# A change to a kernel

A Trainium2 kernel in Tile. Each change is traced through the code before it is run; then its result is given, and at the end why.

## The inputs

From the reference program:

~~~python
D_MODEL = 1024
BATCH = 1
SEQ = 512
DEPTH = 2
N_META = 16
CHUNK = 128
PAD_FRONT = (-N_META) % CHUNK
RET_HEADS = 4
RET_QK_DIM = D_MODEL // 8
RET_V_DIM = 2 * RET_QK_DIM
RET_QK_W = RET_HEADS * RET_QK_DIM
RET_V_W = RET_HEADS * RET_V_DIM
CONV_CH = D_MODEL
CONV_WIDTH = 31
MIX_IN_EVEN = 2 * RET_QK_W + 2 * RET_V_W + 2 * CONV_CH
MIX_OUT_EVEN = RET_V_W + CONV_CH
RET_DECAY_OFFSET = 5.0
ROPE_BASE = 10000.0
SB_HEADS = 16
SB_HEAD_DIM = D_MODEL // SB_HEADS
D_FF = 4 * D_MODEL
EPS = 1e-6
N_EVEN = (DEPTH + 1) // 2
N_ODD = DEPTH // 2
kernel_name = "hybrid_retention_conformer_stickbreaking_trunk"
_first_inputs = setup_inputs
_drawn_inputs = setup_inputs
def setup_inputs(seed: int = 0) -> dict:
    key = jax.random.key(seed)
    ks = jax.random.split(key, 17)
    nrm = lambda kk, shape, s: jax.random.normal(kk, shape, jnp.float32) * s
    return {
        "x": nrm(ks[0], (BATCH, SEQ, D_MODEL), 1.0),
        "meta": nrm(ks[1], (N_META, D_MODEL), 1.0),
        "norm_mix_g": 1.0 + nrm(ks[2], (DEPTH, D_MODEL), 0.02),
        "norm_mlp_g": 1.0 + nrm(ks[3], (DEPTH, D_MODEL), 0.02),
        "even_w_in": nrm(ks[4], (N_EVEN, D_MODEL, MIX_IN_EVEN), D_MODEL ** -0.5),
        "even_ret_gn_g": 1.0 + nrm(ks[5], (N_EVEN, RET_HEADS, RET_V_DIM), 0.02),
        "even_conv_w": nrm(ks[6], (N_EVEN, CONV_WIDTH, CONV_CH), CONV_WIDTH ** -0.5),
        "even_conv_b": nrm(ks[7], (N_EVEN, CONV_CH), 0.01),
        "even_conv_ln_g": 1.0 + nrm(ks[8], (N_EVEN, CONV_CH), 0.02),
        "even_conv_ln_b": nrm(ks[9], (N_EVEN, CONV_CH), 0.01),
        "even_w_out": nrm(ks[10], (N_EVEN, MIX_OUT_EVEN, D_MODEL), MIX_OUT_EVEN ** -0.5),
        "odd_w_qkv": nrm(ks[11], (N_ODD, D_MODEL, 3 * D_MODEL), D_MODEL ** -0.5),
        "odd_q_norm_g": 1.0 + nrm(ks[12], (N_ODD, SB_HEAD_DIM), 0.02),
        "odd_k_norm_g": 1.0 + nrm(ks[13], (N_ODD, SB_HEAD_DIM), 0.02),
        "odd_w_o": nrm(ks[14], (N_ODD, D_MODEL, D_MODEL), D_MODEL ** -0.5),
        "mlp_w1": nrm(ks[15], (DEPTH, D_MODEL, D_FF), D_MODEL ** -0.5),
        "mlp_w2": nrm(ks[16], (DEPTH, D_FF, D_MODEL), D_FF ** -0.5),
    }
def setup_inputs(seed=0):
    import zlib
    import numpy as np
    out = dict(_first_inputs(seed))
    spreads = {}
    factors = {'norm_mlp_g': 2.674,
     'even_ret_gn_g': 6.556,
     'even_conv_b': 6.871,
     'even_conv_ln_g': 5.792,
     'even_conv_ln_b': 8.0,
     'odd_q_norm_g': 8.0,
     'odd_k_norm_g': 8.0}
    for name, (base, spread) in spreads.items():
        noise = np.random.default_rng([zlib.crc32(name.encode()), seed]).standard_normal(out[name].shape)
        drawn = base * np.exp(spread * noise) if base else spread * noise
        out[name] = __import__('jax').numpy.asarray(drawn.astype(out[name].dtype))
    for name, factor in factors.items():
        out[name] = (out[name] * factor).astype(out[name].dtype)
    return out
def setup_inputs(seed=0):
    import zlib
    import numpy as np
    out = dict(_drawn_inputs(seed))
    spreads = {}
    factors = {'even_ret_gn_g': 32.522,
     'even_conv_ln_g': 33.714,
     'even_conv_ln_b': 47.635,
     'odd_q_norm_g': 200.0,
     'odd_k_norm_g': 200.0,
     'norm_mlp_g': 2.932,
     'odd_w_qkv': 4.457,
     'odd_w_o': 4.507}
    for name, (base, spread) in spreads.items():
        noise = np.random.default_rng([zlib.crc32(name.encode()), seed]).standard_normal(out[name].shape)
        drawn = base * np.exp(spread * noise) if base else spread * noise
        out[name] = __import__('jax').numpy.asarray(drawn.astype(out[name].dtype))
    for name, factor in factors.items():
        out[name] = (out[name] * factor).astype(out[name].dtype)
    return out
~~~

## The kernel

This version passes the check below.

~~~python
import math
from contextlib import ExitStack
import numpy as np
import concourse.bass as bass
import concourse.tile as tile
from concourse import mybir
from concourse._compat import with_exitstack
F32 = mybir.dt.float32
F32R = mybir.dt.float32r
BF16 = mybir.dt.bfloat16
AF = mybir.ActivationFunctionType
ALU = mybir.AluOpType
PSUM = bass.MemoryType.PSUM
P = 128
SEQ = 512
NMETA = 16
T = SEQ + NMETA
HT = T // 2
D = 1024
NK = D // P
DFF = 4 * D
TAPS = 31
EPS = 1e-6
RH = 4
SBH = 16
PC_NORM = 0
PC_QN = PC_NORM + 4 * NK
PC_KN = PC_QN + 1
PC_CONVW = PC_KN + 1
PC_CONVB = PC_CONVW + NK * TAPS
PC_LNG = PC_CONVB + NK
PC_LNB = PC_LNG + NK
PC_GN = PC_LNB + NK
NPC = PC_GN + NK
CC_ID = 0
CC_ONE = CC_ID + P
CC_BLK = CC_ONE + P
CC_CAUS = CC_BLK + P
CC_COS = CC_CAUS + P
CC_SIN = CC_COS + T
CC_MASK = CC_SIN + T
CC_KDEC = CC_MASK + RH * P
CC_S = CC_KDEC + RH
CC_S2 = CC_S + RH
NCC = CC_S2 + RH
RET_LOGG = [math.log1p(-(2.0 ** (-5.0 - h))) for h in range(RH)]
RET_GC = [math.exp(P * lg) for lg in RET_LOGG]
DBG = None
KA = 6
def unit_order():
    units = []
    for j in range(NK):
        units += [("w_in", 0, 4096 + j * P), ("w_in", 0, 3072 + j * P)]
    for h in range(RH):
        units += [("w_in", 0, 512 + h * P), ("w_in", 0, h * P)]
        units += [("w_in", 0, 1024 + h * 256 + e * P) for e in range(2)]
        units += [("w_in", 0, 2048 + h * 256 + e * P) for e in range(2)]
    for part in range(2):
        units += [("w_out", part * D, m * P) for m in range(NK)]
    units += mlp_units(0)
    for p in range(8):
        units += [("w_qkv", 0, 2 * D + p * P), ("w_qkv", 0, D + p * P), ("w_qkv", 0, p * P)]
    units += [("w_oa", 0, m * P) for m in range(NK)]
    units += [("w_ob", KA * P, m * P) for m in range(0, NK, NK // (NK - KA))]
    units += mlp_units(1)
    return units
MLP_STEPS = [(1, 0), (1, 1), (2, 0), (1, 2), (2, 1), (1, 3), (2, 2), (2, 3)]
def mlp_units(layer):
    units = []
    for which, c in MLP_STEPS:
        for m in range(NK):
            if which == 1:
                units.append((f"w1_{layer}", 0, c * D + m * P))
            else:
                units.append((f"w2_{layer}", c * D, m * P))
    return units
@with_exitstack
def trunk(ctx, tc, xT, wts, par, con, out):
    nc = tc.nc
    pool = lambda name, **kw: ctx.enter_context(tc.tile_pool(name=name, **kw))
    cp = pool("const", bufs=1)
    wp = pool("wts", bufs=2)
    sp = pool("small", bufs=2)
    act = pool("act", bufs=1)
    def psums():
        st = ExitStack()
        return (st, st.enter_context(tc.tile_pool(name="pmm", bufs=2, space=PSUM)),
                st.enter_context(tc.tile_pool(name="pax", bufs=3, space=PSUM)),
                st.enter_context(tc.tile_pool(name="pst", bufs=1, space=PSUM)))
    psum, pmm, pax, pst = psums()
    ca = cp.tile([P, CC_COS], F32, name="ca")
    nc.scalar.dma_start(ca, con[:, :CC_COS])
    pt = cp.tile([P, PC_CONVW], F32, name="pt")
    nc.scalar.dma_start(pt, par[:, :PC_CONVW])
    ident = ca[:, CC_ID:CC_ID + P]
    ones = ca[:, CC_ONE:CC_ONE + P]
    col = lambda c: pt[:, c:c + 1]
    mcol = lambda c: ptm[:, c - PC_CONVW:c - PC_CONVW + 1]
    h = [act.tile([P, T], F32, name=f"h{m}") for m in range(NK)]
    for m in range(NK):
        nc.sync.dma_start(h[m], xT[m])
    state = {"unit": 0}
    order = unit_order()
    WB = 3
    def weights(what):
        u = state["unit"]
        assert order[u][0] == what, (order[u], what)
        state["unit"] = u + 1
        raw = wp.tile([P, NK, P], F32, tag="raw", name=f"raw{u}", bufs=3)
        nc.sync.dma_start(raw, wts[u])
        hi = wp.tile([P, NK, P], F32R, tag="whi", name=f"whi{u}", bufs=2)
        lo = wp.tile([P, NK, P], F32R, tag="wlo", name=f"wlo{u}", bufs=2)
        nc.scalar.copy(hi, raw)
        eng = nc.gpsimd if what == "w_in" else nc.vector
        eng.tensor_tensor(lo, raw, hi.bitcast(F32), ALU.subtract)
        return hi, lo
    def two(ap):
        return ap.rearrange("p (a b) -> p a b", a=2)
    def gemm(what, x, n, ks=range(NK)):
        hi, lo = weights(what)
        ps = pmm.tile([P, 2, 512], F32, tag="mm", name=f"mm{state['unit']}")
        halves = [(0, HT), (1, HT)] if n == T else [(0, SEQ)]
        w = HT if n == T else SEQ
        last = len(ks) - 1
        for i, k in enumerate(ks):
            xh, xl = x[k]
            for t, (a, b) in enumerate(((hi, xh), (hi, xl), (lo, xh))):
                for hf, _ in halves:
                    nc.tensor.matmul(
                        ps[:, hf, :w], a[:, k, :], b[:, hf * w:hf * w + w],
                        start=(i == 0 and t == 0), stop=(i == last and t == 2),
                    )
        return ps[:, :, :HT] if n == T else ps[:, 0, :SEQ]
    def v2(ap, n):
        return two(ap) if n == T else ap
    def new_set(pl, tag, name):
        return [
            (pl.tile([P, T], F32R, tag=f"{tag}h{k}", name=f"{name}h{k}"),
             pl.tile([P, T], F32R, tag=f"{tag}l{k}", name=f"{name}l{k}"))
            for k in range(NK)
        ]
    def split(dst, src, n):
        nc.scalar.copy(dst[0][:, :n], src)
        nc.vector.tensor_tensor(dst[1][:, :n], src, dst[0][:, :n].bitcast(F32), ALU.subtract)
    def split_g(dst, src, g, n):
        nc.scalar.activation(dst[0][:, :n], src, AF.Copy, scale=g)
        nc.vector.scalar_tensor_tensor(
            dst[1][:, :n], src, g, dst[0][:, :n].bitcast(F32), ALU.mult, ALU.subtract)
    class Sum:
        def __init__(self, name, n):
            self.acc, self.name, self.n, self.i = None, name, n, 0
        def add(self, src):
            if self.acc is None:
                self.acc = src
                return
            new = sp.tile([P, T], F32, tag="sum", name=f"{self.name}s{self.i}")
            self.i += 1
            nc.gpsimd.tensor_tensor(new[:, :self.n], self.acc, src, ALU.add)
            self.acc = new[:, :self.n]
        def total(self, dst, scale, bias=0.0):
            w = HT if self.n == T else SEQ
            for hf in range(self.n // w):
                sl = slice(hf * w, hf * w + w)
                ps = pst.tile([P, 512], F32, tag="st", name=f"{self.name}ps{hf}")[:, :w]
                nc.tensor.matmul(ps, ones, self.acc[:, sl], start=True, stop=True)
                nc.vector.tensor_scalar(dst[:, sl], ps, scale, bias, ALU.mult, ALU.add)
    def square(src, n, name):
        sq = sp.tile([P, T], F32, tag="sq", name=name)
        nc.scalar.square(sq[:, :n], src) if hasattr(nc.scalar, "square") else nc.scalar.activation(sq[:, :n], src, AF.Square)
        return sq[:, :n]
    def rsqrt(dst, xv, shape, name, pl=None, tag="rs"):
        full = [P, shape[1]] if shape[1] < SEQ else [P, T]
        y0 = dst
        t = (pl or sp).tile(full, F32, tag=f"{tag}t", name=f"{name}t", bufs=1)[:, :shape[1]]
        nc.scalar.activation(y0, xv, AF.Abs_reciprocal_sqrt)
        nc.scalar.activation(t, y0, AF.Square)
        nc.vector.scalar_tensor_tensor(t, t, -0.5, xv, ALU.mult, ALU.mult)
        nc.vector.scalar_tensor_tensor(dst, t, 1.5, y0, ALU.add, ALU.mult)
    def rstd(sums, name, scaled=False, pl=None):
        n = sums.n
        xv = sp.tile([P, T], F32, tag="xv", name=f"{name}xv", bufs=1)
        sums.total(xv, 1.0 / D, EPS)
        rb = (pl or sp).tile([P, T], F32, tag="rb", name=f"{name}rb", bufs=1)
        rsqrt(rb[:, :n], xv[:, :n], [P, n], name)
        if scaled:
            nc.vector.tensor_scalar(xv[:, :n], xv[:, :n], EPS, None, ALU.mult)
            return rb, xv
        return rb
    poolA = ExitStack()
    actA = poolA.enter_context(tc.tile_pool(name="actA", bufs=1))
    mix = ExitStack()
    mp = mix.enter_context(tc.tile_pool(name="mix", bufs=1))
    mp2 = mix.enter_context(tc.tile_pool(name="mix2", bufs=2))
    ctm = mp.tile([P, NCC - CC_COS], F32, name="ctm")
    nc.scalar.dma_start(ctm, con[:, CC_COS:])
    ptm = mp.tile([P, NPC - PC_CONVW], F32, name="ptm")
    nc.scalar.dma_start(ptm, par[:, PC_CONVW:])
    ct = lambda c, n=1: ctm[:, c - CC_COS:c - CC_COS + n]
    setA = new_set(actA, "A", "xn")
    s = Sum("n0", T)
    for m in range(NK):
        split_g(setA[m], h[m], col(PC_NORM + m), T)
        s.add(square(h[m], T, f"n0q{m}"))
    rb0 = rstd(s, "n0")
    HW = T + TAPS - 1
    hdn = [mp.tile([P, HW], F32, name=f"hdn{j}") for j in range(NK)]
    def conv(j):
        acc = [mp2.tile([P, T], F32, tag=f"acc{e}", name=f"acc{j}_{e}", bufs=1) for e in range(2)]
        tap = lambda s: mcol(PC_CONVW + j * TAPS + TAPS - 1 - s)
        nc.vector.tensor_scalar(acc[0], hdn[j][:, 0:T], tap(0), mcol(PC_CONVB + j), ALU.mult, ALU.add)
        nc.vector.tensor_scalar(acc[1], hdn[j][:, 1:1 + T], tap(1), None, ALU.mult)
        for s in range(2, TAPS):
            a = acc[s % 2]
            nc.vector.scalar_tensor_tensor(a, hdn[j][:, s:s + T], tap(s), a, ALU.mult, ALU.add)
        nc.vector.tensor_tensor(hdn[j][:, :T], acc[0], acc[1], ALU.add)
        ysum.add(hdn[j][:, :T])
    ysum = Sum("ys", T)
    BIG = 20000
    def background(f, *a):
        keep = tc.cur_priority
        tc.cur_priority = state.setdefault("bg", keep + BIG)
        f(*a)
        state["bg"] = tc.cur_priority
        tc.cur_priority = keep
    def normed(ps, name):
        t = mp2.tile([P, T], F32, tag="xnf", name=name)
        nc.vector.tensor_tensor(two(t), ps, two(rb0), ALU.mult)
        return t
    for j in range(NK):
        nc.gpsimd.memset(hdn[j][:, T:], 0.0)
        t = normed(gemm("w_in", setA, T), f"gt{j}")
        sg = mp2.tile([P, T], F32, tag="sg", name=f"sg{j}")
        nc.scalar.activation(sg, t, AF.Sigmoid)
        nc.gpsimd.tensor_tensor(sg, sg, rb0, ALU.mult)
        pa = gemm("w_in", setA, T)
        nc.vector.tensor_tensor(two(hdn[j][:, :T]), pa, two(sg), ALU.mult)
        background(conv, j)
    setB = new_set(act, "B", "og")
    cos, sin = ct(CC_COS, T), ct(CC_SIN, T)
    for t in (cos, sin):
        nc.gpsimd.tensor_tensor(t, t, rb0, ALU.mult)
    CH = [(512, 16), (384, P), (256, P), (128, P), (0, P)]
    def rotary(ps, name):
        xs = mp2.tile([P, T], F32, tag="rox", name=f"{name}x")
        r = mp2.tile([P, T], F32, tag=name[0] + "r", name=f"{name}r")
        nc.scalar.copy(two(xs[0:64, :]), ps[64:128])
        nc.scalar.copy(two(xs[64:128, :]), ps[0:64])
        nc.vector.tensor_tensor(two(r), ps, two(cos), ALU.mult)
        nc.gpsimd.tensor_tensor(xs, xs, sin, ALU.mult)
        nc.gpsimd.tensor_tensor(r, r, xs, ALU.add)
        return r
    def retention(hd):
        kr = rotary(gemm("w_in", setA, T), f"k{hd}")
        qr = rotary(gemm("w_in", setA, T), f"q{hd}")
        vt = []
        for e in range(2):
            pv = gemm("w_in", setA, T)
            v = mp2.tile([P, T], F32, tag=f"vT{e}", name=f"vT{hd}_{e}", bufs=1)
            nc.vector.tensor_tensor(two(v), pv, two(rb0), ALU.mult)
            vt.append(v)
        gs = []
        for e in range(2):
            t = normed(gemm("w_in", setA, T), f"rgt{hd}_{e}")
            sg = mp2.tile([P, T], F32, tag="sg", name=f"rsg{hd}_{e}")
            nc.scalar.activation(sg, t, AF.Sigmoid)
            g = mp2.tile([P, T], F32, tag=f"gs{e}", name=f"gs{hd}_{e}", bufs=1)
            nc.vector.scalar_tensor_tensor(g, t, mcol(PC_GN + 2 * hd + e), sg, ALU.mult, ALU.mult)
            gs.append(g)
        kdec = ct(CC_KDEC + hd)
        mask = ct(CC_MASK + hd * P, P)
        mv = mp2.tile([P, 5, 2], F32, tag="mv", name=f"mv{hd}", bufs=1)
        nc.gpsimd.memset(mv, 1.0)
        os_ = []
        Pst = None
        for c, (c0, n) in enumerate(CH):
            cs = slice(c0, c0 + n)
            pv = pax.tile([P, 512], F32, tag="ax", name=f"pv{hd}_{c}")
            for e in range(2):
                nc.tensor.transpose(pv[:n, e * P:(e + 1) * P], vt[e][:, cs], ident)
            nc.tensor.transpose(pv[:n, 2 * P:3 * P], kr[:, cs], ident)
            vk = mp2.tile([P, 2 * P], F32, tag="vk", name=f"vk{hd}_{c}")
            nc.scalar.copy(vk[:n], pv[:n, :2 * P])
            kt = mp2.tile([P, P], F32, tag="kt", name=f"kt{hd}_{c}")
            nc.scalar.activation(kt[:n], pv[:n, 2 * P:3 * P], AF.Copy, scale=kdec[:n])
            po = pax.tile([P, 512], F32, tag="ax", name=f"po{hd}_{c}")
            nc.tensor.matmul(po[:n, 256:256 + n], kr[:, cs], qr[:, cs], start=True, stop=True)
            st = mp2.tile([P, P], F32, tag="st", name=f"st{hd}_{c}")
            nc.vector.tensor_tensor(st[:n, :n], po[:n, 256:256 + n], mask[:n, :n], ALU.mult)
            nc.tensor.matmul(po[:n, :256], st[:n, :n], vk[:n], start=True, stop=Pst is None)
            if Pst is not None:
                nc.tensor.matmul(po[:n, :256], qr[:, cs], Pst, start=False, stop=True)
            bs = mp2.tile([P, 6], F32, tag="bs", name=f"bs{hd}_{c}")
            nc.vector.bn_stats(bs[:n], po[:n, :256])
            nc.vector.bn_aggr(mv[:n, c, :], bs[:n])
            o = mp2.tile([P, 256], F32, tag=f"o{c}", name=f"o{hd}_{c}", bufs=1)
            nc.scalar.copy(o[:n], po[:n, :256])
            os_.append(o)
            if c < 4:
                pk = pax.tile([P, 512], F32, tag="ax", name=f"pk{hd}_{c}")
                nc.tensor.matmul(pk[:, :256], kt[:n], vk[:n], start=True, stop=True)
                new = mp2.tile([P, 256], F32, tag="P", name=f"P{hd}_{c}")
                if Pst is None:
                    nc.vector.tensor_copy(new, pk[:, :256])
                else:
                    nc.vector.scalar_tensor_tensor(new, Pst, RET_GC[hd], pk[:, :256], ALU.mult, ALU.add)
                Pst = new
        sc = ct(CC_S + hd)
        sc2 = ct(CC_S2 + hd)
        xv = mp2.tile([P, 5], F32, tag="gxv", name=f"gxv{hd}")
        nc.vector.tensor_scalar(xv, mv[:, :, 1], sc2, EPS, ALU.mult, ALU.add)
        rs = mp2.tile([P, 5], F32, tag="grs", name=f"grs{hd}")
        rsqrt(rs, xv, [P, 5], f"gn{hd}", mp2, "gn")
        nc.vector.tensor_scalar(rs, rs, sc, None, ALU.mult)
        for c, (c0, n) in enumerate(CH):
            nc.vector.tensor_scalar(os_[c][:n], os_[c][:n], mv[:n, c, 0:1], rs[:n, c:c + 1], ALU.subtract, ALU.mult)
        for e in range(2):
            es = slice(e * P, (e + 1) * P)
            pt_ = pax.tile([P, 512], F32, tag="ax", name=f"pt{hd}_{e}")
            px_ = pax.tile([P, 512], F32, tag="ax", name=f"px{hd}_{e}")
            for c, (c0, n) in enumerate(CH):
                d = px_[:, :NMETA] if c == 0 else pt_[:, c0:c0 + P]
                nc.tensor.transpose(d, os_[c][:n, es], ident[:n, :n])
            og = mp2.tile([P, T], F32, tag="xnf", name=f"og{hd}_{e}")
            nc.vector.tensor_tensor(og[:, :SEQ], pt_, gs[e][:, :SEQ], ALU.mult)
            nc.vector.tensor_tensor(og[:, SEQ:], px_[:, :NMETA], gs[e][:, SEQ:], ALU.mult)
            split(setB[2 * hd + e], og, T)
    def conv_norm():
        mu = mp2.tile([P, T], F32, tag="mu", name="mu", bufs=1)
        ysum.total(mu, 1.0 / D)
        s = Sum("ln", T)
        for j in range(NK):
            y = hdn[j][:, :T]
            nc.vector.tensor_tensor(y, y, mu, ALU.subtract)
            s.add(square(y, T, f"lnq{j}"))
        return rstd(s, "ln", pl=mp2)
    for hd in range(RH):
        if hd == RH - 1:
            rl = conv_norm()
        retention(hd)
    for m in range(NK):
        ps = gemm("w_out", setB, T)
        nc.vector.tensor_tensor(two(h[m]), ps, two(h[m]), ALU.add)
    setC = new_set(actA, "A", "cv")
    for j in range(NK):
        y = hdn[j][:, :T]
        sg = mp2.tile([P, T], F32, tag="sg", name=f"lsg{j}")
        tt = mp2.tile([P, T], F32, tag="xnf", name=f"ltt{j}")
        nc.vector.tensor_tensor(y, y, rl, ALU.mult)
        nc.scalar.activation(sg, y, AF.Sigmoid, scale=mcol(PC_LNG + j), bias=mcol(PC_LNB + j))
        nc.gpsimd.tensor_scalar(tt, y, mcol(PC_LNG + j), mcol(PC_LNB + j), ALU.mult, ALU.add)
        nc.vector.tensor_tensor(tt, tt, sg, ALU.mult)
        split(setC[j], tt, T)
    def residual(what, x, n, norm=None, xset=None, name="", keep=True):
        s = Sum(name, n) if norm is not None else None
        for m in range(NK):
            ps = gemm(what, x, n)
            nc.vector.tensor_tensor(v2(h[m][:, :n], n), ps, v2(h[m][:, :n], n), ALU.add)
            if norm is not None:
                split_g(xset[m], h[m][:, :n], col(PC_NORM + norm * NK + m), n)
                s.add(square(h[m][:, :n], n, f"{name}q{m}"))
        return s
    setD = new_set(act, "B", "x1")
    s = residual("w_out", setC, T, 2, setD, "n1")
    mix.close()
    if DBG:
        DBG("h_mix0", h)
    def mlp(layer, x, s, n, mine, after):
        rb = rstd(s, f"m{layer}")
        with tc.tile_pool(name=f"mlp{layer}", bufs=1) as pl, tc.tile_pool(name=f"mlpt{layer}", bufs=2) as pt2:
            hid = {}
            res = None
            for which, c in MLP_STEPS:
                if which == 1:
                    hid[c] = new_set(*(mine if c % 2 == 0 else (pl, "C")), f"hid{layer}{c}")
                    for m in range(NK):
                        ps = gemm(f"w1_{layer}", x, n)
                        r = pt2.tile([P, T], F32, tag="r", name=f"r{layer}{c}{m}")[:, :n]
                        q = pt2.tile([P, T], F32, tag="q", name=f"q{layer}{c}{m}")[:, :n]
                        nc.vector.scalar_tensor_tensor(v2(r, n), ps, 0.0, v2(rb[:, :n], n), ALU.max, ALU.mult)
                        dh, dl = hid[c][m]
                        nc.scalar.activation(dh[:, :n], r, AF.Square)
                        nc.scalar.activation(q, r, AF.Square)
                        nc.vector.tensor_tensor(dl[:, :n], q, dh[:, :n].bitcast(F32), ALU.subtract)
                elif c < 3:
                    residual(f"w2_{layer}", hid[c], n)
                else:
                    res = after(hid[c])
        return res
    setE = None
    def after0(x):
        nonlocal setE
        setE = new_set(act, "B", "x2")
        return residual("w2_0", x, T, 1, setE, "n2")
    s = mlp(0, setD, s, T, (actA, "A"), after0)
    if DBG:
        DBG("h_l0", h)
    rb, e2 = rstd(s, "n2", True)
    poolA.close()
    psum.close()
    att = ExitStack()
    ap1 = att.enter_context(tc.tile_pool(name="att1", bufs=1))
    ap2 = att.enter_context(tc.tile_pool(name="att2", bufs=2))
    attp = ExitStack()
    pqk = attp.enter_context(tc.tile_pool(name="pqk", bufs=3, space=PSUM))
    pat = attp.enter_context(tc.tile_pool(name="pat", bufs=4, space=PSUM))
    NQ, MW = 4, 32
    zero = ap1.tile([P, 1], F32, name="zero")
    nc.gpsimd.memset(zero, 0.0)
    blk = ca[:, CC_BLK:CC_BLK + P]
    caus = ap1.tile([P, P], BF16, name="caus")
    nc.vector.tensor_copy(caus, ca[:, CC_CAUS:CC_CAUS + P])
    idb = ap1.tile([P, P], BF16, name="idb")
    nc.vector.tensor_copy(idb, ident)
    Eb = [ap1.tile([P, T - P * q], F32, name=f"E{q}") for q in range(NQ)]
    for q in range(NQ):
        nc.gpsimd.memset(Eb[q][:, 0:1], 1.0)
    Wm = [ap1.tile([P, NQ, 2, MW], F32, name=f"Wm{b}") for b in range(2)]
    vT = ap1.tile([P, T + MW], F32, name="vT")
    nc.gpsimd.memset(vT[:, T:], 0.0)
    KQ = [256, 256, 384, 512]
    wTh = [ap1.tile([P, KQ[k]], F32R, name=f"wTh{k}") for k in range(4)]
    wTl = [ap1.tile([P, KQ[k]], F32R, name=f"wTl{k}") for k in range(4)]
    mTh = ap1.tile([P, SEQ], F32R, name="mTh")
    mTl = ap1.tile([P, SEQ], F32R, name="mTl")
    vm = [ap1.tile([P, 2, 2, 64], F32R, name=f"vm{b}") for b in range(2)]
    for t in (wTh[0][:, P:], wTl[0][:, P:], mTh, mTl, vm[0], vm[1]):
        nc.gpsimd.memset(t.bitcast(F32), 0.0)
    for t in Wm:
        nc.gpsimd.memset(t, 0.0)
    oT = [ap1.tile([P, SEQ], F32, name=f"oT{p}") for p in range(8)]
    def gemm_parts(what, x, n, ks=range(NK), w=None):
        hi, lo, at = w or (*weights(what), 0)
        state["part"] = state.get("part", 0) + 1
        width = HT if n == T else SEQ
        parts = []
        for hf in range(n // width):
            ps = pqk.tile([P, 512], F32, tag="qk", name=f"qk{state['part']}_{hf}")
            parts.append((slice(hf * width, hf * width + width), ps[:, :width]))
        for i, k in enumerate(ks):
            xh, xl = x[k]
            for t, (a, b) in enumerate(((hi, xh), (hi, xl), (lo, xh))):
                for sl, ps in parts:
                    nc.tensor.matmul(ps, a[:, at + i, :], b[:, sl], start=(i == 0 and t == 0), stop=(i == len(ks) - 1 and t == 2))
        return parts
    def bank(name, tag="at", bufs=None):
        return pat.tile([P, 512], F32, tag=tag, name=name, bufs=bufs)
    pe = bank("pe2", "qs", 1)
    for q in range(NQ):
        nc.tensor.matmul(pe[:, q:q + 1], s.acc[:, q * P:(q + 1) * P], ones[:, 0:1], start=True, stop=True)
    e2t = ap1.tile([P, NQ, 2], F32, name="e2t")
    for a in range(2):
        nc.vector.tensor_scalar(e2t[:, :, a], pe[:, :NQ], EPS / D, EPS * EPS, ALU.mult, ALU.add)
    def queries(p):
        (_, ps), = gemm_parts("w_qkv", setE, SEQ)
        raw = sp.tile([P, T], F32, tag="sum", name=f"qraw{p}")[:, :SEQ]
        nc.scalar.copy(raw, ps)
        hl = ap1.tile([P, 2, SEQ], F32R, tag="qhl", name=f"qhl{p}")
        nc.scalar.activation(hl[:, 0], raw, AF.Copy, scale=col(PC_QN))
        nc.vector.scalar_tensor_tensor(hl[:, 1], raw, col(PC_QN), hl[:, 0].bitcast(F32), ALU.mult, ALU.subtract)
        pq = bank(f"pq{p}", "qs", 1)
        for q in range(NQ):
            nc.tensor.transpose(pq[:, q * P:(q + 1) * P], raw[:, q * P:(q + 1) * P], ident)
        sq = sp.tile([P, T], F32, tag="sq", name=f"qsq{p}")[:, :SEQ]
        nc.scalar.activation(sq, pq, AF.Square)
        xv = ap2.tile([P, NQ, 2], F32, tag="qxv", name=f"qxv{p}")
        nc.vector.tensor_reduce(xv, sq.rearrange("p (q a d) -> p q a d", q=NQ, a=2), mybir.AxisListType.X, ALU.add)
        nc.vector.scalar_tensor_tensor(xv, xv, 1.0 / 64, e2t, ALU.mult, ALU.add)
        y = ap2.tile([P, NQ, 2], F32, tag="qy", name=f"qy{p}")
        t = ap2.tile([P, NQ, 2], F32, tag="qt", name=f"qt{p}")
        nc.scalar.activation(y, xv, AF.Abs_reciprocal_sqrt)
        nc.vector.tensor_tensor(t, y, y, ALU.mult)
        nc.vector.scalar_tensor_tensor(t, t, -0.5, xv, ALU.mult, ALU.mult)
        nc.vector.scalar_tensor_tensor(y, t, 1.5, y, ALU.add, ALU.mult)
        ys = ap2.tile([P, 2, NQ, 2], F32, tag="qs", name=f"qs{p}")
        nc.vector.tensor_scalar(ys[:, 0], y, -0.125, None, ALU.mult)
        nc.vector.tensor_scalar(ys[:, 1], y, 0.125, None, ALU.mult)
        return hl, ys
    def keys(p):
        raw = sp.tile([P, T], F32, tag="sum", name=f"kraw{p}")
        xv = ap1.tile([P, T], F32, tag="hxv", name=f"kxv{p}")
        sq = sp.tile([P, T], F32, tag="sq", name=f"ksq{p}")
        parts = gemm_parts("w_qkv", setE, T)
        for sl, ps in parts:
            nc.scalar.copy(raw[:, sl], ps)
        nc.gpsimd.tensor_tensor(sq, raw, raw, ALU.mult)
        for sl, ps in parts:
            pq = bank(f"pk{p}{sl.start}", "qs", 1)[:, :HT]
            nc.tensor.matmul(pq, blk, sq[:, sl], start=True, stop=True)
            nc.vector.scalar_tensor_tensor(xv[:, sl], pq, 1.0 / 64, e2[:, sl], ALU.mult, ALU.add)
        y = ap1.tile([P, T], F32, tag="hy", name=f"ky{p}")
        rsqrt(y, xv, [P, T], f"k{p}")
        nc.vector.scalar_tensor_tensor(y, raw, col(PC_KN), y, ALU.mult, ALU.mult)
        hl = ap1.tile([P, 2, T], F32R, tag="khl", name=f"khl{p}")
        nc.scalar.copy(hl[:, 0], y)
        nc.vector.tensor_tensor(hl[:, 1], y, hl[:, 0].bitcast(F32), ALU.subtract)
        return hl
    def pair_qkv(p):
        for sl, ps in gemm_parts("w_qkv", setE, T):
            nc.vector.tensor_tensor(vT[:, sl], ps, rb[:, sl], ALU.mult)
        nc.gpsimd.tensor_copy(vT[:, SEQ + MW:], vT[:, SEQ:T])
        vs = ap2.tile([P, 4, 2, 2, 64], F32R, tag="vs", name=f"vs{p}")
        pk = bank(f"pv{p}", "qs", 1)
        for c in range(4):
            nc.tensor.transpose(pk[:, c * P:(c + 1) * P], vT[:, c * P:(c + 1) * P], ident)
        pk4 = pk.rearrange("p (c a d) -> p c a d", c=4, a=2)
        nc.scalar.copy(vs[:, :, :, 0, :], pk4)
        nc.vector.tensor_tensor(vs[:, :, :, 1, :], pk4, vs[:, :, :, 0, :].bitcast(F32), ALU.subtract)
        pm = bank(f"pm{p}", "qs", 1)
        nc.tensor.transpose(pm[:MW + NMETA, 0:P], vT[:, SEQ:], ident)
        m = vm[p % 2]
        for a in range(2):
            r = slice(32 * a, 32 * a + NMETA)
            src = pm[r, a * 64:(a + 1) * 64]
            nc.scalar.copy(m[r, a, 0, :], src)
            nc.vector.tensor_tensor(m[r, a, 1, :], src, m[r, a, 0, :].bitcast(F32), ALU.subtract)
        k = keys(p)
        q, ys = queries(p)
        Q2, K2 = [], []
        for a in range(2):
            rows = slice(64 * a, 64 * a + 64)
            q2 = ap2.tile([P, 2, SEQ], F32R, tag=f"Q2{a}", name=f"Q2_{p}{a}")
            k2 = ap2.tile([P, T], F32R, tag=f"K2{a}", name=f"K2_{p}{a}")
            for hf in range(2):
                dst = slice(64 * hf, 64 * hf + 64)
                nc.sync.dma_start(q2[dst].bitcast(F32), q[rows].bitcast(F32))
                nc.sync.dma_start(k2[dst].bitcast(F32), k[rows, hf].bitcast(F32))
            Q2.append(q2)
            K2.append(k2)
        return Q2, K2, ys, vs, m
    def weights_of(p, a, Q2, K2, ys, wm):
        Ws = []
        for q in range(NQ):
            n = T - P * q
            nx = n - NMETA
            E = Eb[q]
            W = ap2.tile([P, nx], F32, tag=f"W{q}", name=f"W{p}{a}{q}", bufs=1)
            kp = ap2.tile([P, n], F32, tag=f"kp{q}", name=f"kp{p}{a}{q}", bufs=1)
            sg = ap2.tile([P, n], F32, tag=f"sp{q}", name=f"sp{p}{a}{q}", bufs=1)
            if q == 0:
                parts = [(0, HT, 0), (HT, HT, 0)]
            else:
                w = max(n, 256)
                parts = [(T - w, w, w - n)]
            off = 0
            for i, (k0, w, skip) in enumerate(parts):
                pz = bank(f"pz{p}{a}{q}{i}")
                for t in range(2):
                    nc.tensor.matmul(pz[:, :w], Q2[a][:, t, q * P:(q + 1) * P], K2[a][:, k0:k0 + w],
                                     start=(t == 0), stop=(t == 1 and i > 0))
                if i == 0:
                    nc.tensor.matmul(pz[:, skip:skip + P], idb, caus, start=False, stop=True)
                m = w - skip
                nc.scalar.activation(kp[:, off:off + m], pz[:, skip:w], AF.Sigmoid, scale=ys[:, 0, q, a:a + 1])
                nc.scalar.activation(sg[:, off:off + m], pz[:, skip:w], AF.Sigmoid, scale=ys[:, 1, q, a:a + 1])
                off += m
            nc.vector.tensor_tensor_scan(E[:, 1:n], kp[:, :n - 1], zero.to_broadcast([P, n - 1]), 1.0, ALU.mult, ALU.add)
            nc.vector.tensor_tensor(W, sg[:, :nx], E[:, :nx], ALU.mult)
            nc.gpsimd.tensor_tensor(wm[:, q, a, :NMETA], sg[:, nx:n], E[:, nx:n], ALU.mult)
            Ws.append(W)
        return Ws
    def values_of(p, a, Ws, vs):
        for kb in (3, 2, 1, 0):
            nq = (kb + 1) * P
            px = bank(f"pw{p}{a}{kb}")
            for q in range(kb + 1):
                nc.tensor.transpose(px[:, q * P:(q + 1) * P], Ws[q][:, (kb - q) * P:(kb - q + 1) * P], ident)
            nc.scalar.copy(wTh[kb][:, :nq], px[:, :nq])
            nc.vector.tensor_tensor(wTl[kb][:, :nq], px[:, :nq], wTh[kb][:, :nq].bitcast(F32), ALU.subtract)
        po = bank(f"po{p}{a}")
        for kb in (3, 2, 1, 0):
            for t, wt in enumerate((wTh, wTl)):
                nc.tensor.matmul(po[:, :KQ[kb]], vs[:, kb, a], wt[kb],
                                 start=(kb == 3 and t == 0), stop=False)
        return po
    def pair(p, Q2, K2, ys, vs, vmt):
        wm = Wm[p % 2]
        po = []
        for a in range(2):
            Ws = weights_of(p, a, Q2, K2, ys, wm)
            po.append(values_of(p, a, Ws, vs))
        pm = bank(f"pmt{p}")
        for q in range(NQ):
            nc.tensor.transpose(pm[:2 * MW, q * P:(q + 1) * P], wm[:, q], ident)
        nc.scalar.copy(mTh[:2 * MW], pm[:2 * MW])
        nc.vector.tensor_tensor(mTl[:2 * MW], pm[:2 * MW], mTh[:2 * MW].bitcast(F32), ALU.subtract)
        for a in range(2):
            for t, wt in enumerate((mTh, mTl)):
                nc.tensor.matmul(po[a], vmt[:, a], wt, start=False, stop=(t == 1))
            me, other = slice(64 * a, 64 * a + 64), slice(64 * (1 - a), 64 * (1 - a) + 64)
            tmp = ap2.tile([P, SEQ], F32, tag="otmp", name=f"otmp{p}{a}", bufs=1)
            nc.scalar.copy(tmp[me], po[a][other])
            nc.vector.tensor_tensor(oT[p][me], po[a][me], tmp[me], ALU.add)
    for p in range(8):
        pair(p, *pair_qkv(p))
    setO = new_set(act, "B", "oS")
    for p in range(8):
        split(setO[p], oT[p], SEQ)
    for m in range(NK):
        (_, ps), = gemm_parts("w_oa", setO, SEQ, range(KA))
        nc.vector.tensor_tensor(h[m][:, :SEQ], ps, h[m][:, :SEQ], ALU.add)
    att.close()
    poolA = ExitStack()
    actA = poolA.enter_context(tc.tile_pool(name="actA", bufs=1))
    setF = new_set(actA, "A", "x3")
    s = Sum("n3", SEQ)
    kb = NK - KA
    for m in range(NK):
        if m % (NK // kb) == 0:
            w = weights("w_ob")
        (_, ps), = gemm_parts("w_ob", setO, SEQ, range(KA, NK), (*w, m % (NK // kb) * kb))
        nc.vector.tensor_tensor(h[m][:, :SEQ], ps, h[m][:, :SEQ], ALU.add)
        split_g(setF[m], h[m][:, :SEQ], col(PC_NORM + 3 * NK + m), SEQ)
        s.add(square(h[m][:, :SEQ], SEQ, f"n3q{m}"))
    attp.close()
    psum, pmm, pax, pst = psums()
    def after1(x):
        for m in range(NK):
            ps = gemm("w2_1", x, SEQ)
            nc.vector.tensor_tensor(h[m][:, :SEQ], ps, h[m][:, :SEQ], ALU.add)
            nc.sync.dma_start(out[m], h[m][:, :SEQ])
    mlp(1, setF, s, SEQ, (act, "B"), after1)
    poolA.close()
    psum.close()
    assert state["unit"] == len(order)
def constants():
    f = np.float32
    c = np.zeros((P, NCC), f)
    half = 64
    inv = (f(10000.0) ** (-np.arange(half, dtype=f) / f(half))).astype(f)
    pos = (639 - np.arange(T)).astype(f)
    ang = (inv[:, None] * pos[None, :]).astype(f).astype(np.float64)
    c[:, CC_COS:CC_COS + T] = np.concatenate([np.cos(ang), np.cos(ang)])
    c[:, CC_SIN:CC_SIN + T] = np.concatenate([-np.sin(ang), np.sin(ang)])
    i = np.arange(P, dtype=np.float64)
    for hd, lg in enumerate(RET_LOGG):
        m = np.where(i[:, None] >= i[None, :], np.exp(lg * i)[:, None], 0.0) * P ** -0.5
        c[:, CC_MASK + hd * P:CC_MASK + (hd + 1) * P] = m
        c[:, CC_KDEC + hd] = np.exp(lg * (P + i)) * P ** -0.5
        c[:, CC_S + hd] = np.exp(-lg * i)
        c[:, CC_S2 + hd] = np.exp(-2 * lg * i)
    c[:, CC_ID:CC_ID + P] = np.eye(P)
    c[:, CC_ONE:CC_ONE + P] = 1.0
    c[:, CC_BLK:CC_BLK + P] = np.kron(np.eye(2), np.ones((64, 64)))
    c[:, CC_CAUS:CC_CAUS + P] = np.where(i[None, :] > i[:, None], 0.0, -1e30)
    return c
def layout(x, meta, norm_mix_g, norm_mlp_g, even_w_in, even_ret_gn_g, even_conv_w, even_conv_b,
           even_conv_ln_g, even_conv_ln_b, even_w_out, odd_w_qkv, odd_q_norm_g, odd_k_norm_g,
           odd_w_o, mlp_w1, mlp_w2):
    a = lambda v: np.asarray(v)
    tok = np.concatenate([a(meta), a(x)[0]])[::-1]
    xT = np.ascontiguousarray(tok.T.reshape(NK, P, T))
    mats = {"w_in": a(even_w_in)[0], "w_out": a(even_w_out)[0], "w_qkv": a(odd_w_qkv)[0], "w_o": a(odd_w_o)[0]}
    for layer in range(2):
        mats[f"w1_{layer}"] = a(mlp_w1)[layer]
        mats[f"w2_{layer}"] = a(mlp_w2)[layer]
    order = unit_order()
    wts = np.empty((len(order), P, NK, P), np.float32)
    for u, (name, r, c) in enumerate(order):
        if name == "w_ob":
            kb = NK - KA
            m = mats["w_o"][r:, c:c + D // kb].reshape(kb, P, NK // kb, P)
            wts[u] = m.transpose(1, 2, 0, 3).reshape(P, NK, P)
        else:
            wts[u] = mats["w_o" if name == "w_oa" else name][r:r + D, c:c + P].reshape(NK, P, P).transpose(1, 0, 2)
    cols = lambda v: a(v).reshape(-1, NK, P).transpose(2, 0, 1).reshape(P, -1)
    par = np.concatenate([
        cols(norm_mix_g), cols(norm_mlp_g),
        np.concatenate([a(odd_q_norm_g)[0]] * 2)[:, None], np.concatenate([a(odd_k_norm_g)[0]] * 2)[:, None],
        a(even_conv_w)[0].reshape(TAPS, NK, P).transpose(2, 1, 0).reshape(P, -1),
        cols(even_conv_b), cols(even_conv_ln_g), cols(even_conv_ln_b), cols(even_ret_gn_g),
    ], axis=1)
    assert par.shape == (P, NPC)
    return {"xT": xT, "wts": wts, "par": np.ascontiguousarray(par), "con": constants()}
def build(arrays):
    import concourse.bacc as bacc
    nc = bacc.Bacc("TRN2", target_bir_lowering=False, num_devices=1)
    ins = {n: nc.dram_tensor(n, v.shape, F32, kind="ExternalInput").ap() for n, v in arrays.items()}
    out = nc.dram_tensor("out", (NK, P, SEQ), F32, kind="ExternalOutput").ap()
    with tile.TileContext(nc) as tc:
        trunk(tc, ins["xT"], ins["wts"], ins["par"], ins["con"], out)
    return nc
def kernel(**inputs):
    from concourse.bass_utils import run_bass_kernel_spmd
    arrays = layout(**inputs)
    nc = build(arrays)
    r = run_bass_kernel_spmd(nc, [arrays], core_ids=[0]).results[0]["out"]
    r = np.asarray(r).reshape(D, SEQ)
    return np.ascontiguousarray(r.T[::-1])[None]
~~~

## The check

Each version is built for the chip and then run in the instruction-level simulator with its race detector on. The run must end, and the outputs must be finite and agree with the reference within bounds. A version can fail by a data race, a semaphore race, a deadlock, NaN or inf, wrong values, a read of memory that it has not written, or a refusal by the build. The simulator fills memory that was never written with NaN and refuses most reads of bytes that still belong to an earlier tile. Tile gives a tile its slot at its first write; tiles of one tag take their slots in the order in which the code first writes them, while other ready work may be reordered; a deadlock over slots is found when the kernel is built.

## Change 1, to the kernel above

~~~diff
--- before.py
+++ after.py
@@ -51,10 +51,12 @@
     units = []
     for j in range(NK):
         units += [("w_in", 0, 4096 + j * P), ("w_in", 0, 3072 + j * P)]
-    for h in range(RH):
-        units += [("w_in", 0, 512 + h * P), ("w_in", 0, h * P)]
-        units += [("w_in", 0, 1024 + h * 256 + e * P) for e in range(2)]
-        units += [("w_in", 0, 2048 + h * 256 + e * P) for e in range(2)]
+    for h in range(RH + 1):
+        if h < RH:
+            units += [("w_in", 0, 512 + h * P), ("w_in", 0, h * P)]
+            units += [("w_in", 0, 1024 + h * 256 + e * P) for e in range(2)]
+        if h > 0:
+            units += [("w_in", 0, 2048 + (h - 1) * 256 + e * P) for e in range(2)]
     for part in range(2):
         units += [("w_out", part * D, m * P) for m in range(NK)]
     units += mlp_units(0)
@@ -111,7 +113,7 @@
         hi = wp.tile([P, NK, P], F32R, tag="whi", name=f"whi{u}", bufs=2)
         lo = wp.tile([P, NK, P], F32R, tag="wlo", name=f"wlo{u}", bufs=2)
         nc.scalar.copy(hi, raw)
-        eng = nc.gpsimd if what == "w_in" else nc.vector
+        eng = nc.gpsimd if u < 34 else nc.vector
         eng.tensor_tensor(lo, raw, hi.bitcast(F32), ALU.subtract)
         return hi, lo
     def two(ap):
@@ -258,14 +260,6 @@
             v = mp2.tile([P, T], F32, tag=f"vT{e}", name=f"vT{hd}_{e}", bufs=1)
             nc.vector.tensor_tensor(two(v), pv, two(rb0), ALU.mult)
             vt.append(v)
-        gs = []
-        for e in range(2):
-            t = normed(gemm("w_in", setA, T), f"rgt{hd}_{e}")
-            sg = mp2.tile([P, T], F32, tag="sg", name=f"rsg{hd}_{e}")
-            nc.scalar.activation(sg, t, AF.Sigmoid)
-            g = mp2.tile([P, T], F32, tag=f"gs{e}", name=f"gs{hd}_{e}", bufs=1)
-            nc.vector.scalar_tensor_tensor(g, t, mcol(PC_GN + 2 * hd + e), sg, ALU.mult, ALU.mult)
-            gs.append(g)
         kdec = ct(CC_KDEC + hd)
         mask = ct(CC_MASK + hd * P, P)
         mv = mp2.tile([P, 5, 2], F32, tag="mv", name=f"mv{hd}", bufs=1)
@@ -304,6 +298,16 @@
                 else:
                     nc.vector.scalar_tensor_tensor(new, Pst, RET_GC[hd], pk[:, :256], ALU.mult, ALU.add)
                 Pst = new
+        return mv, os_
+    def gated(hd, mv, os_):
+        gs = []
+        for e in range(2):
+            t = normed(gemm("w_in", setA, T), f"rgt{hd}_{e}")
+            sg = mp2.tile([P, T], F32, tag="sg", name=f"rsg{hd}_{e}")
+            nc.scalar.activation(sg, t, AF.Sigmoid)
+            g = mp2.tile([P, T], F32, tag=f"gs{e}", name=f"gs{hd}_{e}", bufs=1)
+            nc.vector.scalar_tensor_tensor(g, t, mcol(PC_GN + 2 * hd + e), sg, ALU.mult, ALU.mult)
+            gs.append(g)
         sc = ct(CC_S + hd)
         sc2 = ct(CC_S2 + hd)
         xv = mp2.tile([P, 5], F32, tag="gxv", name=f"gxv{hd}")
@@ -333,10 +337,14 @@
             nc.vector.tensor_tensor(y, y, mu, ALU.subtract)
             s.add(square(y, T, f"lnq{j}"))
         return rstd(s, "ln", pl=mp2)
-    for hd in range(RH):
+    held = None
+    for hd in range(RH + 1):
+        new = retention(hd) if hd < RH else None
         if hd == RH - 1:
             rl = conv_norm()
-        retention(hd)
+        if held:
+            gated(hd - 1, *held)
+        held = new
     for m in range(NK):
         ps = gemm("w_out", setB, T)
         nc.vector.tensor_tensor(two(h[m]), ps, two(h[m]), ALU.add)
~~~

### Trace

Step 1, the hunks in order.
- `unit_order`: the retention units become a loop over h in 0..4. It emits k, q, v0, v1 of head h when `h < RH`, then the two gate units of head h-1 when `h > 0`.
- `weights`: the engine choice for `lo` goes from `what == "w_in"` to `u < 34`. It touches tags `raw`, `whi`, `wlo`.
- `retention`: the gate block is removed (tags `xnf`, `sg`, `gs0`, `gs1`, two gemms in tag `mm`).
- `retention` now ends with `return mv, os_`. A new `gated(hd, mv, os_)` holds the gate block and the old tail: `gxv`, `grs`, the group-norm scaling, the `pt_`/`px_` transposes in PSUM tag `ax`, and the split into setB.
- The driver runs hd in 0..4: `retention(hd)`, `conv_norm` when hd is 3, then `gated(hd - 1, *held)`. The tags `mv` and `o0`..`o4` now live across two heads.

Step 2, unit order. The conv phase takes units 0..15. The list then gives h=0: 16..19 (k, q, v0, v1); h=1: 20..23 for head 1 and 24, 25 for gate 0; h=2: 26..31; h=3: 32..37; h=4: 38, 39 for gate 3. The driver calls retention(0) (4 gemms), retention(1) (4), gated(0) (2), and so on up to gated(3) alone. `conv_norm` calls no gemm. The assertion in `weights` compares only the name, but the columns agree trip by trip as well. The total stays 40, so the `state["unit"] == len(order)` line holds.

Step 3, the `lo` engine. Units 34..39 now subtract on VectorE; 0..33 stay on GpSimd. Operands are `raw`, `hi.bitcast(F32)` and `lo`, all in SBUF and starting at partition 0. VectorE already takes the same instruction for `w_out`. The operands are legal and the values unchanged.

Step 4, names. `gated` uses `ct`, `mcol`, `normed`, `CH`, `setB`, `ident`, all from the enclosing scope. `mv` and `os_` arrive as arguments. `new` in the driver is an outer variable and `retention` has its own local `new`. `kdec`, `mask`, `vt`, `kr` and `qr` are used only inside `retention`. No name is missing. The rows of `mv` not written for c=0 (n=16) come from `nc.gpsimd.memset(mv, 1.0)`, so nothing unwritten is read.

Step 5, the lifetime of `mv`. Question: can mv1 obtain a slot while mv0 is held? The line is `mv = mp2.tile([P, 5, 2], F32, tag="mv", ..., bufs=1)`. The first write of mv1, the memset, needs mv0 released. The last readers of mv0 are in gated(0): `xv` reads `mv[:, :, 1]`, and the five `tensor_scalar` lines read `mv[:n, c, 0:1]`. They come after retention(1) in the code, but other ready work may go ahead of the blocked memset. What they need is `gxv`, `grs`, the `gn` scratch and in-place writes to os_ of head 0. None of these needs anything of retention(1): `gxv` and `grs` are first written only in `gated`. So mv0 can be released by reordering, and `mv` alone does not close a cycle.

Step 6, the lifetime of the outputs. `o = mp2.tile([P, 256], F32, tag=f"o{c}", ..., bufs=1)` gives one slot per chunk index. o0_c is filled in retention(0) by `nc.scalar.copy(o[:n], po[:n, :256])`. Its last readers are the transposes in gated(0), `nc.tensor.transpose(d, os_[c][:n, es], ident[:n, :n])`, for e=0 and e=1. So the copy into o1_c, in retention(1), must follow both transposes of head 0's chunk c. Those transposes write `px_` and `pt_`, both of tag `ax`.

Step 7, the tag `ax`, with bufs=3. Question: can pt0_0 and px0_0 be placed before retention(1) finishes? Tiles of one tag are first written in code order. In the new code that order after head 0's chunks is: pv1_0, po1_0, pk1_0, pv1_1, po1_1, pk1_1, pv1_2, po1_2, pk1_2, pv1_3, po1_3, pk1_3, pv1_4, po1_4, and only then px0_0 and pt0_0 of gated(0).

By hand, for head 1:
- pv1_0 takes a slot and is freed after the vk and kt copies.
- po1_0 takes a slot. Its readers are the mask multiply, `bn_stats` and the copy into o1_0. That last copy waits for slot `o0`, so po1_0 stays held.
- pk1_0 takes a slot and is freed once `new` has been computed from it.
- pv1_1 comes and goes. po1_1 is held the same way, by the copy into o1_1.
- pk1_1 and pv1_2 pass through the one remaining slot.
- po1_2 takes that slot and is held by o1_2. All three `ax` slots are now occupied by po1_0, po1_1, po1_2.
- pk1_2 needs a fourth and cannot start.

Everything behind pk1_2 in the tag waits, px0_0 and pt0_0 among it. `bs` with two slots does not matter here: bn_aggr into mv1 can complete after step 5, and po1_c would still await its copy.

Step 8, closing the circle. Copy into o1_0 waits on the release of o0_0. That release waits on the transposes of head 0 into px0_0 and px0_1. These wait for an `ax` slot, behind pk1_2. pk1_2 waits on the release of po1_0, po1_1 or po1_2. po1_0's release waits on the copy into o1_0. Each wait is forced by a slot count, by a tile's last readers or by the order of first writes in `ax`, so no reordering breaks it. More room in SBUF would not help, because the counts are set by `bufs`. Before the change the transposes of head 0 preceded every `ax` tile of head 1, and the circle did not exist.

Step 9, whether another path frees po1_c. Scheduling priority only orders ready instructions; the copy is not ready. `background` applies to `conv` alone and uses no `ax`. The gate gemms of gated(0) use tag `mm`, so they proceed but free nothing in `ax`. No path remains.

Step 10, the rest. The move of `conv_norm` after retention(3) puts its reads of `hdn` and its use of `pst` later in code; it uses tags `mu`, `sum`, `sq`, `xv`, `rb` and no `ax`. `vT0`/`vT1` with one slot are read only by the transposes inside `retention`, so head 1 can refill them after head 0's transposes. `kr` and `qr` have two slots each and are likewise finished within `retention`. `gs{e}` with one slot is written and read inside `gated`. SBUF sizes are unchanged, since no tag or count was added. The arithmetic of each head is untouched.

Step 11, weighing. The single fault found is the slot cycle between `o{c}` (one slot) and `ax` (three slots). It is met on the first overlap, retention(1) before gated(0), on every schedule, and would be found while the kernel is being built, before any value is computed. No competing race or wrong value was found. The forecast is a deadlock over slots.

Verdict before the run: it deadlocks (chance of passing: 3 in 100).

### Result

The version deadlocked.

~~~text
DeadlockException: Deadlock detected!
Tile mv2_2530 (needed by I-2531, InstMemset from kernel.py::266) is waiting for a slot of tag 'mv' of pool 'mix2' (bufs=1); all of that tag's slots are held by mv1_2020.
Tile o1_0_2038 (needed by I-2039, InstTensorCopy from kernel.py::290) is waiting for a slot of tag 'o0' of pool 'mix2' (bufs=1); all of that tag's slots are held by o0_0_1688.
Tile o1_1_2061 (needed by I-2062, InstTensorCopy from kernel.py::290) is waiting for a slot of tag 'o1' of pool 'mix2' (bufs=1); all of that tag's slots are held by o0_1_1711.
Tile pk1_2_2086 (needed by I-2087, InstMatmult from kernel.py::294) is waiting for a slot of tag 'ax' of pool 'pax' (bufs=3); all of that tag's slots are held by po1_0_2030, po1_1_2052, po1_2_2075.
Tile o1_2_2084 (needed by I-2085, InstTensorCopy from kernel.py::290) is waiting for a slot of tag 'o2' of pool 'mix2' (bufs=1); all of that tag's slots are held by o0_2_1734.
Tile vT2_0_2471 (needed by I-2472, InstTensorTensor from kernel.py::261) is waiting for a slot of tag 'vT0' of pool 'mix2' (bufs=1); all of that tag's slots are held by vT1_0_1961.
Tile mm31_2648 (needed by I-2649, InstMatmult from kernel.py::131) is waiting for a slot of tag 'mm' of pool 'pmm' (bufs=2); all of that tag's slots are held by mm29_2422, mm30_2479.
Tile vT2_1_2528 (needed by I-2529, InstTensorTensor from kernel.py::261) is waiting for a slot of tag 'vT1' of pool 'mix2' (bufs=1); all of that tag's slots are held by vT1_1_2018.
Tile whi32_2804 (needed by I-2806, InstTensorCopy from kernel.py::115) is waiting for a slot of tag 'whi' of pool 'wts' (bufs=2); all of that tag's slots are held by whi30_2644, whi31_2705.
Tile raw35_2983 (needed by I-2984, InstDMACopy from kernel.py::112) is waiting for a slot of tag 'raw' of pool 'wts' (bufs=3); all of that tag's slots are held by raw32_2802, raw33_2864, raw34_2926.
If the tiles on a line above must be live at the same time, raise bufs= for their tag or give some of them another tag.
[cut]
~~~

## Trying a fix

Step 8 found it: the message's `pk1_2` waits for `ax` behind `po1_0`, `po1_1` and `po1_2`, while `o1_0`, `o1_1` and `o1_2` wait for slots of head 0. Two heads live need two slots per `o{c}`; `mv` shares that lifetime and gets two as well.

~~~diff
--- before.py
+++ after.py
@@ -263,5 +263,5 @@
         kdec = ct(CC_KDEC + hd)
         mask = ct(CC_MASK + hd * P, P)
-        mv = mp2.tile([P, 5, 2], F32, tag="mv", name=f"mv{hd}", bufs=1)
+        mv = mp2.tile([P, 5, 2], F32, tag="mv", name=f"mv{hd}", bufs=2)
         nc.gpsimd.memset(mv, 1.0)
         os_ = []
@@ -287,5 +287,5 @@
             nc.vector.bn_stats(bs[:n], po[:n, :256])
             nc.vector.bn_aggr(mv[:n, c, :], bs[:n])
-            o = mp2.tile([P, 256], F32, tag=f"o{c}", name=f"o{hd}_{c}", bufs=1)
+            o = mp2.tile([P, 256], F32, tag=f"o{c}", name=f"o{hd}_{c}", bufs=2)
             nc.scalar.copy(o[:n], po[:n, :256])
             os_.append(o)
~~~

Head 1 copies its chunks into second slots, so each `po1_c` is released and `ax` reaches the transposes of `gated(0)`. Head 2 reuses slots whose last readers stand earlier in the code. The five `o{c}` tags add 5120 bytes per partition and `mv` 64 with padding. The mix phase sums to about 205088 bytes before, 210272 after, against roughly 212992 usable. That thin margin is the main risk; the arithmetic is unchanged. Chance of passing: 90 in 100.

The patched version passed the check.

The run confirms that two slots per `o{c}` cure the circle and that the larger mix phase fits; the patched version was not run on a chip. The byte totals are a tally that no run printed. The new count for `o{c}` was not run without the one for `mv`, so the need of a second `mv` slot is unproven; by step 5 one slot closes no circle alone. Head 1's chunks still come before `gated(0)`; only SBUF is given up. Tags by head parity, with one slot each, would serve as well.

## Why change 1 failed

The rule comes from the setting: tiles of one tag are first written in code order. A tile's slot is freed only after its last access, here its last reader. When a tail moves behind the next head's body, one slot is too few for a tile that the tail still reads if the body fills `ax` with tiles that wait to be copied into that tile's tag, and the tail's last read needs an `ax` slot behind them. The passing kernel was protected by doing the transposes inside `retention`.

On a chip. The build stops while the instructions are being ordered, so no program exists and nothing reaches a chip.

The trace in hindsight. The forecast was right, and by the real cause. Steps 6 to 8 decided it and hold. The links of their circle that the printed lines do not name, among them px0_0 behind pk1_2, follow from the code and its order of first writes. The result settles the doubt of step 5: mv2 waits on mv1, so mv0 had been released. It also fits step 9: mm29 and mm30 hold `mm`, so the gate tiles of head 0, mm25 and mm26, had gone through. The patched version passed with the unit order and the late `conv_norm` unchanged, which bears out steps 2 and 10. The list of `conv_norm`'s tags in step 10 leaves out the scratch tag `rst`, which changes nothing here.

To carry over. When a stage's tail is moved behind the next trip's body, list the tiles that now live across both trips, then walk each shared tag in first-write order. Check whether the tail needs a slot that the body's blocked copies are holding.
